# A change to a kernel

A Trainium2 kernel in Tile. Each change is traced through the code before it is run; then its result is given, and at the end why.

## The inputs

From the reference program:

~~~python
D_MODEL = 1024
BATCH = 1
SEQ = 1024
DEPTH = 1
GRID_W = 64
CTX_LEN = 256
EPS = 1e-6
CONV_W = 4
N_BRANCH = 3
S5_WIDTH = D_MODEL // 2
S5_GROUP = 16
S5_GROUPS = S5_WIDTH // S5_GROUP
S5_STATE = 64
M2_HEAD_DIM = 64
M2_INNER = D_MODEL
M2_HEADS = M2_INNER // M2_HEAD_DIM
M2_GROUPS = 4
M2_HPG = M2_HEADS // M2_GROUPS
M2_STATE = 64
M2_CHUNK = 128
M2_CONV_DIM = M2_INNER + 2 * M2_GROUPS * M2_STATE
LRU_WIDTH = D_MODEL // 2
LRU_BLOCKS = 8
LRU_BLOCK = LRU_WIDTH // LRU_BLOCKS
LRU_C = 8.0
N_EXPERTS = 16
CAPACITY = 2
D_EXPERT = D_MODEL
D_IN = S5_WIDTH + M2_INNER + M2_CONV_DIM + 2 * M2_HEADS + 2 * LRU_WIDTH + N_BRANCH * D_MODEL
kernel_name = 'hybrid_s5_ssd_rglru_ecmoe_diffusion'
~~~

The reference program's inputs, by name, type and shape:

~~~text
x: float32 [1, 1024, 1024]
c: float32 [1, 1024]
ctx: float32 [1, 256, 1024]
c_ctx: float32 [1024]
w_mod: float32 [1, 1024, 6144]
b_mod: float32 [1, 6144]
norm1_g: float32 [1, 1024]
norm2_g: float32 [1, 1024]
w_in: float32 [1, 1024, 7200]
s5_lam_re: float32 [1, 2, 32, 64]
s5_lam_im: float32 [1, 2, 32, 64]
s5_log_step: float32 [1, 2, 32]
s5_b_re: float32 [1, 2, 32, 64, 16]
s5_b_im: float32 [1, 2, 32, 64, 16]
s5_c_re: float32 [1, 2, 32, 16, 64]
s5_c_im: float32 [1, 2, 32, 16, 64]
s5_d: float32 [1, 512]
s5_w_glu: float32 [1, 512, 2048]
m2_conv_w: float32 [1, 4, 1536]
m2_conv_b: float32 [1, 1536]
m2_dt_bias: float32 [1, 2, 16]
m2_a_log: float32 [1, 2, 16]
m2_d: float32 [1, 16]
m2_norm_g: float32 [1, 1024]
m2_w_out: float32 [1, 1024, 1024]
lru_conv_w: float32 [1, 4, 512]
lru_conv_b: float32 [1, 512]
lru_w_a: float32 [1, 2, 8, 64, 64]
lru_b_a: float32 [1, 2, 512]
lru_w_x: float32 [1, 2, 8, 64, 64]
lru_b_x: float32 [1, 2, 512]
lru_lam: float32 [1, 2, 512]
lru_w_out: float32 [1, 512, 1024]
w_o: float32 [1, 1024, 1024]
moe_w_router: float32 [1, 1024, 16]
moe_w1: float32 [1, 16, 1024, 1024]
moe_w3: float32 [1, 16, 1024, 1024]
moe_w2: float32 [1, 16, 1024, 1024]
final_norm_g: float32 [1024]
~~~

## The kernel

This version passes the check below. Parts that the changes do not touch are left out, as marked.

~~~python
import math
from contextlib import ExitStack
import concourse.bass as bass
import concourse.tile as tile
from concourse import mybir
from concourse._compat import with_exitstack
F32 = mybir.dt.float32
F32R = mybir.dt.float32r
U32 = mybir.dt.uint32
I32 = mybir.dt.int32
AF = mybir.ActivationFunctionType
ALU = mybir.AluOpType
AX = mybir.AxisListType
PSUM = bass.MemoryType.PSUM
DRAM = bass.MemoryType.DRAM
P = 128
D = 1024
KC = 8
S = 1024
SC = 256
ST = S + SC
EPS = 1e-6
WPRI = 1500
T5B = 7
ERAW = 26
S5B = {"Pm": 1, "Gt": 2, "co": 1, "si": 1, "rho": 1, "M": 2}
TWO_PI = 2.0 * math.pi
INV_2PI = 1.0 / TWO_PI
MAGIC = 1.5 * 2.0 ** 23
RC1 = 6.28125
RC2 = TWO_PI - RC1
OFF_U, OFF_Z, OFF_XBC, OFF_DT, OFF_XL, OFF_GL, OFF_G = 0, 512, 1536, 3072, 3104, 3616, 4128
def dap(t, off, dims):
    return bass.AP(tensor=t.tensor, offset=t.offset + off, ap=[list(d) for d in dims])
@with_exitstack
def backbone(ctx: ExitStack, tc: tile.TileContext, I, out, dbg=None, stop=None):
    nc = tc.nc
    V, A, G, T, Y = nc.vector, nc.scalar, nc.gpsimd, nc.tensor, nc.sync
    def emit(name, t, dt=F32):
        if dbg is None:
            return
        shape = tuple(t.shape)
        o = nc.dram_tensor("dbg_" + name, shape, dt, kind="ExternalOutput").ap()
        Y.dma_start(o, t)
        dbg.append("dbg_" + name)
    cp = ctx.enter_context(tc.tile_pool(name="const", bufs=1))
    dr = ctx.enter_context(tc.tile_pool(name="dram", bufs=1, space=DRAM))
    wstack = ctx.enter_context(ExitStack())
    wp = wstack.enter_context(tc.tile_pool(name="wp", bufs=2))
    psstack = ctx.enter_context(ExitStack())
    psp = psstack.enter_context(tc.tile_pool(name="psp", bufs=1, space=PSUM, reuse_waits="tile"))
    bankh = [lambda nm: psp.tile([P, 512], F32, tag="b", name=nm, bufs=5)]
    def bank(name):
        return bankh[0](name)
    def pbank(name):
        return psp.tile([P, 512], F32, tag="pp", name=name, bufs=3)
    ident = cp.tile([P, P], F32, name="ident")
    jp = cp.tile([P, P], F32, name="jp")
    G.iota(jp, pattern=[[1, P]], base=0, channel_multiplier=-1, allow_small_or_imprecise_dtypes=True)
    V.tensor_scalar(ident, jp, 0.0, None, op0=ALU.is_equal)
    mle = cp.tile([P, P], F32, name="mle")
    V.tensor_scalar(mle, jp, 0.0, None, op0=ALU.is_ge)
    mge = cp.tile([P, P], F32, name="mge")
    V.tensor_scalar(mge, jp, 0.0, None, op0=ALU.is_le)
    ones = cp.tile([P, P], F32, name="ones")
    V.memset(ones, 1.0)
    epsc = cp.tile([P, 1], F32, name="epsc")
    V.memset(epsc, EPS)
    hstack = ExitStack()
    hp = hstack.enter_context(tc.tile_pool(name="hp", bufs=1))
    hxh = hp.tile([P, KC, S], F32R, name="hxh")
    hxl = hp.tile([P, KC, S], F32R, name="hxl")
    cstack = ExitStack()
    hcp = cstack.enter_context(tc.tile_pool(name="hcp", bufs=1, reuse_waits="tile"))
    hch = hcp.tile([P, KC, SC], F32R, name="hch")
    hcl = hcp.tile([P, KC, SC], F32R, name="hcl")
    pcols = cp.tile([P, P], F32, name="pcols")
    ccols = cp.tile([P, 64], F32, name="ccols")
    with tc.tile_pool(name="pq", bufs=1, reuse_waits="tile") as pq:
        prow = pq.tile([P, P], F32, name="prow")
        PC = {}
        at = 0
        G.memset(prow, 0.0)
        for nm, src, n in (("b_mod", I["b_mod"], 48), ("n1g", I["norm1_g"], 8), ("m2g", I["m2_norm_g"], 8),
                           ("m2cb", I["m2_conv_b"], 12), ("lcb", I["lru_conv_b"], 4),                            ("lba", I["lru_b_a"], 8), ("lbx", I["lru_b_x"], 8), ("llam", I["lru_lam"], 8)):
# ... lines 86 to 88 left out
        crow = pq.tile([64, P], F32, name="crow")
# ... lines 90 to 95 left out
        V.tensor_copy(ccols, pb[:, P:P + 64])
    def pc(nm, k):
        return pcols[:, PC[nm] + k:PC[nm] + k + 1]
    with tc.tile_pool(name="p0", bufs=1, reuse_waits="tile") as p0:
        craw = p0.tile([P, KC, 2], F32, name="craw")
        Y.dma_start(craw[:, :, 0], dap(I["c"], 0, [[KC, P], [1, KC]]))
        Y.dma_start(craw[:, :, 1], dap(I["c_ctx"], 0, [[KC, P], [1, KC]]))
        scc = cp.tile([P, KC, 2], F32, name="scc")
        A.activation(scc, craw, AF.Silu)
        ss = p0.tile([P, 10], F32, name="ss")
        xhT = [p0.tile([P, ST], F32, name=f"xhT{k}") for k in range(KC)]
        xts = []
        for i in range(10):
            xt = p0.tile([P, D], F32, tag="xt", name=f"xt{i}", bufs=5)
# ... lines 110 to 112 left out
            jk = p0.tile([P, D], mybir.dt.bfloat16, tag="jk", name=f"jk{i}", bufs=1)
            A.activation(jk, xt, AF.Square, accum_out=ss[:, i:i + 1])
            v = p0.tile([P, 4], F32, tag="v", name=f"v{i}", bufs=3)
# ... lines 116 to 134 left out
        pm = bank("pm")
        for j in range(KC):
            wm = p0.tile([P, 2048], F32, tag="wm", name=f"wm{j}", bufs=2)
# ... lines 138 to 140 left out
        mrow = p0.tile([2, 2048], F32, tag="wm", name="mrow", bufs=2)
# ... lines 142 to 148 left out
        modT = p0.tile([P, 16, 2], F32, name="modT")
        V.tensor_add(modT, pmt[:, 0:32].rearrange("p (k e) -> p k e", e=2),
                     pcols[:, PC["b_mod"]:PC["b_mod"] + 16][:, :, None].to_broadcast([P, 16, 2]))
        gs = p0.tile([P, 8, 2], F32, name="gs")
# ... lines 153 to 164 left out
    def load_w(src, ld, col, m, nk, nm):
        with tc.high_priority(offset=WPRI):
            raw = wp.tile([P, nk, m], F32, tag="raw", name="raw_" + nm, bufs=3)
            Y.dma_start(raw, dap(src, col, [[ld, P], [P * ld, nk], [1, m]]))
            hi = wp.tile([P, nk, m], F32R, tag="whi", name="whi_" + nm, bufs=2)
            lo = wp.tile([P, nk, m], F32R, tag="wlo", name="wlo_" + nm, bufs=2)
            A.copy(hi, raw)
            V.tensor_sub(lo, raw, hi.bitcast(F32))
        return hi, lo
    def mm3(ps, wh, wl, xh, xl, nk, first=True, last=True):
        for k in range(nk):
            T.matmul(ps, wh(k), xh(k), start=(first and k == 0), stop=False)
            T.matmul(ps, wh(k), xl(k), start=False, stop=False)
            T.matmul(ps, wl(k), xh(k), start=False, stop=(last and k == nk - 1))
    def proj(col, m, joint, nm, evac):
        hi, lo = load_w(I["w_in"], 7200, col, m, KC, nm)
        chunks = [(0, 512, hxh, hxl, 0), (512, 512, hxh, hxl, 512)]
        if joint:
            chunks.append((1024, 256, hch, hcl, 0))
        for (t0, n, xh, xl, s0) in chunks:
            ps = pbank(f"pj_{nm}_{t0}")
            mm3(ps[:m, :n], lambda k: hi[:, k, :], lambda k: lo[:, k, :], lambda k: xh[:, k, s0:s0 + n], lambda k: xl[:, k, s0:s0 + n], KC)
            with tc.high_priority(offset=WPRI):
                evac(ps, t0, n)
    s5_dram = dr.tile([4, P, S], F32, name="s5_dram")
    xcd = [dr.tile([P, 1283], F32, name=f"xcd{t}") for t in range(4)]
    gld = [dr.tile([P, S], F32, name=f"gld{t}") for t in range(4)]
    xbcd = [dr.tile([P, 2, S], F32, name=f"xbcd{t}") for t in range(4)]
    bcd = [dr.tile([P, 2, S], F32, name=f"bcd{t}") for t in range(4)]
    dt = cp.tile([P, 320], F32, name="dt")
    xed = dr.tile([10, P, 4, 512], F32, name="xed")
    btd = dr.tile([10, P, 256], F32, name="btd")
    szd = [dr.tile([P, 2, S], F32, name=f"szd{t}") for t in range(4)]
    dtb = cp.tile([32, 1], F32, name="dtb")
    Y.dma_start(dtb, dap(I["m2_dt_bias"], 0, [[1, 32], [1, 1]]))
    with tc.tile_pool(name="p1", bufs=1, reuse_waits="tile") as p1:
        NT = 19
        lam = p1.tile([P, 2, 32], F32, name="lam")
        pl = bank("pl")
        for e, nm in enumerate(("s5_lam_re", "s5_lam_im")):
            ln = p1.tile([32, 2, 64], F32, tag="ln", name=f"ln{e}", bufs=2)
# ... lines 206 to 208 left out
        step = p1.tile([P, 32], F32, name="step")
# ... lines 210 to 212 left out
        arai = p1.tile([P, 2, 32], F32, name="arai")
        V.tensor_mul(arai, lam, step[:, None, :].to_broadcast([P, 2, 32]))
        a8 = p1.tile([P, 2, 32], F32, name="a8")
        V.tensor_scalar(a8, arai, 8.0, None, op0=ALU.mult)
        nA = p1.tile([P, NT], F32, name="nA")
# ... lines 218 to 225 left out
        nJ = p1.tile([P, 160], F32, name="nJ")
# ... lines 227 to 230 left out
        pidx = p1.tile([64, 4], F32, name="pidx")
        G.iota(pidx[:, 0:1], pattern=[[1, 1]], base=0, channel_multiplier=1, allow_small_or_imprecise_dtypes=True)
        par = p1.tile([64, 2], F32, name="par")
# ... lines 234 to 238 left out
        eye16 = p1.tile([64, 16], F32, name="eye16")
        V.reduce_sum(eye16, ident[0:64, 0:64].rearrange("p (g o) -> p o g", o=16), axis=AX.X)
        d16 = p1.tile([64, 8], F32, name="d16")
        Y.dma_start(d16, dap(I["s5_d"], 0, [[1, 64], [64, 8]]))
        def sincos(ang, tmp, co, si):
            V.tensor_scalar(tmp, ang, INV_2PI, MAGIC, op0=ALU.mult, op1=ALU.add)
            V.tensor_scalar(tmp, tmp, MAGIC, None, op0=ALU.subtract)
            V.scalar_tensor_tensor(ang, tmp, -RC1, ang, op0=ALU.mult, op1=ALU.add)
            V.scalar_tensor_tensor(ang, tmp, -RC2, ang, op0=ALU.mult, op1=ALU.add)
            V.tensor_scalar(ang, ang, -math.pi, math.pi, op0=ALU.max, op1=ALU.min)
            A.activation(si, ang, AF.Sin)
            A.activation(tmp, ang, AF.Sin, scale=0.5)
            A.activation(tmp, tmp, AF.Square)
            V.tensor_scalar(co, tmp, -2.0, 1.0, op0=ALU.mult, op1=ALU.add)
        pw = p1.tile([P, 2, 32, NT], F32, name="pw")
        if True:
            shp = [P, 32, NT]
            q5 = lambda nm, n: p1.tile([P, 640], F32, tag="tt", name=nm, bufs=4)[:, 0:n]
            q4 = lambda nm, n: p1.tile([P, 512], F32, tag="td", name=nm, bufs=5)[:, 0:n]
# ... lines 258 to 283 left out
            cB = p1.tile([P, 3, 32, 16], F32, name="cB")
# ... lines 285 to 298 left out
            Cn = p1.tile([P, 2, 512], F32, name="Cn")
            for e, nm in enumerate(("s5_c_re", "s5_c_im")):
                cb_ = bank(f"cb{e}")
                for b in range(4):
                    ct_ = p1.tile([P, 2, 64], F32, tag="ln", name=f"cld{e}{b}", bufs=2)
# ... lines 304 to 307 left out
        ud = [dr.tile([P, 640], F32, name=f"ud{c}") for c in range(8)]
        yd = [dr.tile([P, 4, P], F32, name=f"yd{c}") for c in range(8)]
        def u_proj(ctile):
            u = p1.tile([P, 8, 160], F32, tag="ac", name=f"ush{ctile}", bufs=3)
            def ev(ps, t0, n):
                if t0 < S:
                    h = t0 // 512
                    A.copy(u[:, :, 32 + h:160:2], ps.rearrange("p (t w) -> p t w", w=64))
                else:
                    A.copy(u[:, :, 0:32], ps[:, :n].rearrange("p (c t) -> p t c", t=8))
            proj(OFF_U + ctile * P, P, True, f"u{ctile}", ev)
            for g in range(8):
                Y.dma_start(dap(ud[2 * ctile + g // 4], (g % 4) * 160 + 7 * 16 * 640, [[640, 16], [-16 * 640, 8], [1, 160]]), u[16 * g:16 * g + 16])
        rd = [dr.tile([64, 240], F32, name=f"rd{h}") for h in range(8)]
        st5 = {}
        def s5_tab(hb):
# ... lines 324 to 326 left out
            t5 = lambda nm, n=640: p1.tile([P, n], F32, tag="tt", name=f"{nm}{hb}", bufs=4)
# ... lines 328 to 330 left out
            co = p1.tile(sh3, F32, tag="co", name=f"co{hb}", bufs=S5B["co"])
            si = p1.tile(sh3, F32, tag="si", name=f"si{hb}", bufs=S5B["si"])
            V.tensor_mul(ang, a8[:, 1, gsl, None].to_broadcast(sh3), nJ[:, None, :].to_broadcast(sh3))
            sincos(ang, tmp, co, si)
            mc = p1.tile([P, 4, 32], F32, tag="mc", name=f"mc{hb}", bufs=1)
# ... lines 336 to 339 left out
            rho = p1.tile([P, 4, P], F32, tag="rho", name=f"rho{hb}", bufs=S5B["rho"])
            r8 = p1.tile([P, 4], F32, tag="r8", name=f"r8{hb}", bufs=2)
# ... lines 342 to 351 left out
            PT = [t5("pta"), t5("ptb")]
# ... lines 353 to 359 left out
            Pm = p1.tile([P, 2, 4, P], F32, tag="Pm", name=f"Pm{hb}", bufs=S5B["Pm"])
# ... lines 361 to 370 left out
            Gt = p1.tile([P, 2, 4, 144], F32, tag="Gt", name=f"Gt{hb}", bufs=S5B["Gt"])
# ... lines 372 to 389 left out
            rsb = p1.tile([64, 240], F32, tag="rsb", name=f"rsb{hb}", bufs=2)
# ... lines 391 to 399 left out
            M = p1.tile([P, 4, P], F32, tag="M", name=f"M{hb}", bufs=S5B["M"])
# ... lines 401 to 403 left out
        def s5_dat(hb):
            ctile, half = divmod(hb, 2)
            t5 = lambda nm, n=512: p1.tile([P, n], F32, tag="td", name=f"{nm}{hb}", bufs=5)
            co, si, rho, Pm, Gt, M = st5.pop(hb)
            U = p1.tile([P, 641], F32, tag="U", name=f"U{hb}", bufs=2)
# ... lines 409 to 414 left out
            fin = p1.tile([P, 2, 4], F32, tag="fin", name=f"fin{hb}", bufs=2)
            ta = p1.tile([P, 2, 4, 32], F32, tag="ta", name=f"ta{hb}", bufs=1)
# ... lines 417 to 434 left out
            W = [t5("wa"), t5("wb")]
# ... lines 436 to 461 left out
            ys = p1.tile([P, 4, P], F32, tag="td", name=f"ys{hb}", bufs=5)
            A.copy(ys, yp)
            Y.dma_start(yd[hb], ys)
            if half == 1:
                yl = p1.tile([P, 8, P], F32, tag="ac", name=f"yl{ctile}", bufs=3)
                for g in range(8):
                    Y.dma_start(yl[16 * g:16 * g + 16], dap(yd[2 * ctile + g // 4], (g % 4) * P, [[512, 16], [16 * 512, 8], [1, P]]))
                yn = p1.tile([P, S], F32, tag="ac", name=f"yn{ctile}", bufs=3)
                A.activation(yn.rearrange("p (h t w) -> p t w h", h=2, t=8), yl.rearrange("p t (w h) -> p t w h", h=2), AF.Gelu_apprx_tanh)
                Y.dma_start(s5_dram[ctile], yn)
        def conv_proj(col, wcol, bias, nm, func, dst, tok=None):
            xp = p1.tile([P, 1286], F32, tag="xp", name="xp_" + nm, bufs=2)
            G.memset(xp[:, 0:2], 0.0)
            G.memset(xp[:, 1026:1029], 0.0)
            G.memset(xp[:, 1285:1286], 0.0)
            def ev(ps, t0, n):
                o = 2 + t0 if t0 < S else 1029
                A.copy(xp[:, o:o + n], ps[:, :n])
            proj(col, P, True, nm, ev)
            ac = p1.tile([P, 1283], F32, tag="ac", name="ac_" + nm, bufs=3)
# ... lines 482 to 492 left out
            for (c0, n) in ((8, 2), (0, 4), (4, 4)):
# ... lines 494 to 497 left out
                ts_ = p1.tile([P, 512], F32, tag="td", name=f"ts_{nm}{c0}", bufs=5)
# ... lines 499 to 504 left out
        def xl_task(t):
            conv_proj(OFF_XL + t * P, lambda k: ccols[:, 48 + 4 * k + t:49 + 4 * k + t], pc("lcb", t), f"xl{t}", None, lambda ac: Y.dma_start(xcd[t], ac))
        def gl_task(t):
            def ev(ps, t0, n):
                gt = p1.tile([P, 512], F32, tag="td", name=f"gt{t}_{t0}", bufs=5)
                A.activation(gt, ps, AF.Gelu_apprx_tanh)
                Y.dma_start(gld[t][:, t0:t0 + n], gt)
            proj(OFF_GL + t * P, P, False, f"gl{t}", ev)
        def xb_store(t, ac):
            if t < 8:
                Y.dma_start(xbcd[t // 2][:, t % 2, :], ac[:, 0:S])
                return
            for gg in range(2):
                for cpy in range(2):
                    Y.dma_start(bcd[2 * (t % 2) + gg][64 * cpy:64 * cpy + 64, (t - 8) // 2, :], ac[64 * gg:64 * gg + 64, 0:S])
        def xb_task(t):
            conv_proj(OFF_XBC + t * P, lambda k: ccols[:, 12 * k + t:12 * k + t + 1], pc("m2cb", t), f"xb{t}", AF.Silu, lambda ac: xb_store(t, ac), t)
        def dt_task():
            dtT = p1.tile([32, ST], F32, tag="ac", name="dtT", bufs=3)
            def dt_ev(ps, t0, n):
                A.activation(dtT[:, t0:t0 + n], ps[:32, :n], AF.Identity, bias=dtb)
            proj(OFF_DT, 32, True, "dt", dt_ev)
            pd = bank("pd")
            for c in range(10):
                T.transpose(pd[:, c * 32:c * 32 + 32], dtT[:, c * P:(c + 1) * P], ident[:32, :32])
            V.tensor_copy(dt, pd[:, 0:320])
        tasks = [lambda t=t: xb_task(t) for t in (8, 10, 0, 1, 2, 3, 9, 11, 4, 5, 6, 7)]
        tasks += [lambda t=t: xl_task(t) for t in range(4)] + [lambda t=t: gl_task(t) for t in range(4)]
        s5_tab(0)
        for ctile in range(4):
            u_proj(ctile)
        dt_task()
        for hb in range(8):
            if hb < 7:
                s5_tab(hb + 1)
            s5_dat(hb)
            n = 3 if hb < 4 else 2
            for _ in range(n):
                if tasks:
                    tasks.pop(0)()
        for t in tasks:
            t()
    if dbg is not None:
        emit("s5", s5_dram)
    cstack.close()
    def softplus(x, n, pool, nm):
        t = [pool.tile([P, n], F32, tag=f"sp{q}", name=f"sp{q}_{nm}", bufs=1) for q in range(3)]
        A.activation(t[0], x, AF.Abs)
        A.activation(t[0], t[0], AF.Exp, scale=-1.0)
        V.tensor_scalar(t[1], t[0], 2.0, None, op0=ALU.add)
        V.reciprocal(t[1], t[1])
        V.tensor_mul(t[0], t[0], t[1])
        V.tensor_mul(t[1], t[0], t[0])
        V.tensor_scalar(t[2], t[1], 1.0 / 15.0, None, op0=ALU.mult)
        for q in (13, 11, 9, 7, 5, 3):
            V.scalar_tensor_tensor(t[2], t[2], 1.0 / q, t[1], op0=ALU.add, op1=ALU.mult)
        V.scalar_tensor_tensor(t[2], t[2], 1.0, t[0], op0=ALU.add, op1=ALU.mult)
        V.tensor_scalar(t[1], x, 0.0, None, op0=ALU.max)
        V.scalar_tensor_tensor(x, t[2], 2.0, t[1], op0=ALU.mult, op1=ALU.add)
    lru_dram = dr.tile([4, P, S], F32, name="lru_dram")
    modd = dr.tile([4, D], F32, name="modd")
    m2_dram = [dr.tile([P, 2, S], F32, name=f"m2_dram{g}") for g in range(4)]
    rowsd = dr.tile([4, 2, 4, S], F32, name="rowsd")
    rbd = dr.tile([1, S], F32, name="rbd")
    with tc.tile_pool(name="p2", bufs=1, reuse_waits="tile") as p2:
        n3 = [P, 10, 2, 16]
        softplus(dt, 320, p2, "d")
        dtv = dt.rearrange("p (c d h) -> p c d h", c=10, d=2)
        arow = p2.tile([P, 32], F32, name="arow")
        Y.dma_start(arow, dap(I["m2_a_log"], 0, [[0, P], [1, 32]]))
        A.activation(arow, arow, AF.Exp)
        la = p2.tile(n3, F32, name="la")
        V.scalar_tensor_tensor(la.rearrange("p c d h -> p c (d h)"), dt.rearrange("p (c e) -> p c e", c=10), -1.0,
                               arow[:, None, :].to_broadcast([P, 10, 32]), op0=ALU.mult, op1=ALU.mult)
        lf = la.rearrange("p c d h -> p (c d h)")
        pA = bank("pA")
        T.matmul(pA[:, 0:320], mle, lf, start=True, stop=True)
        pT = bank("pT")
        T.matmul(pT[:, 0:320], ones, lf, start=True, stop=True)
        pB = bank("pB")
        T.matmul(pB[:, 0:320], mge, lf, start=True, stop=True)
        XA = p2.tile(n3, F32, name="XA")
        for d, pp_ in ((0, pA), (1, pB)):
            V.tensor_copy(XA[:, :, d], pp_[:, 0:320].rearrange("p (c d h) -> p c d h", c=10, d=2)[:, :, d])
        At = p2.tile(n3, F32, name="At")
        V.tensor_copy(At.rearrange("p c d h -> p (c d h)"), pT[:, 0:320])
        dtd = p2.tile(n3, F32, name="dtd")
        V.tensor_sub(dtd, At, XA)
        V.tensor_scalar(dtd, dtd, 0.0, None, op0=ALU.min)
        A.activation(dtd, dtd, AF.Exp)
        V.tensor_mul(dtd, dtd, dtv)
        decS = p2.tile([P, 10, 16], F32, name="decS")
        A.activation(decS[0:64, 0:2], At[0:64, 8:10, 0], AF.Exp)
# ... lines 598 to 600 left out
        rw = p2.tile([32, S], F32, tag="Sn", name="rw", bufs=2)
        for h in range(2):
            pr_ = bank(f"prw{h}")
            for q in range(4):
                T.transpose(pr_[0:32, q * P:(q + 1) * P], XA[:, 4 * h + q].rearrange("p d h -> p (d h)"), ident)
            V.tensor_copy(rw[:, h * 512:(h + 1) * 512], pr_[0:32, :])
        for d in range(2):
            Y.dma_start(dap(rowsd, d * 4 * S, [[8 * S, 4], [S, 4], [1, S]]), rw[16 * d:16 * d + 16])
        Dc = p2.tile([P, 8], F32, name="Dc")
        for hh in range(2):
            Y.dma_start(Dc[64 * hh:64 * hh + 64, :], dap(I["m2_d"], hh, [[0, 64], [2, 8]]))
        ssum = p2.tile([P, S], F32, name="ssum")
        cf = lambda k: (8, 9)[k] if k < 2 else k - 2
        cb = lambda k: (9, 8)[k] if k < 2 else 9 - k
        def states():
            Sp = None
            v16 = lambda t: t.rearrange("p (h e) -> p h e", h=16)
            for k in range(9):
                st = [bank(f"st{k}_{q}") for q in range(2)]
                for d, c in ((0, cf(k)), (1, cb(k))):
                    xk = p2.tile([P, 1280], F32, tag="xk", name=f"xk{k}{d}", bufs=3)
                    Y.dma_start(xk[:, 0:D].rearrange("p (g e) -> p g e", g=4), xed[c][:, :, 0:256])
                    Y.dma_start(xk[:, D:D + 256], btd[c])
                    xd = p2.tile([P, D], F32, tag="xd", name=f"xd{k}{d}", bufs=2)
                    G.tensor_mul(v16(xd), v16(xk[:, 0:D]), dtd[:, c, d, :, None].to_broadcast([P, 16, 64]))
                    for g in range(4):
                        T.matmul(st[g // 2][64 * d:64 * d + 64, (g % 2) * 256:(g % 2 + 1) * 256],
                                 xk[:, D + 64 * g:D + 64 * g + 64], xd[:, 256 * g:256 * g + 256], start=True, stop=True)
                Sn = p2.tile([P, D], F32, tag="Sn", name=f"Sn{k}", bufs=2)
                if k > 0:
                    V.tensor_mul(v16(Sn), v16(Sp), decS[:, k, :, None].to_broadcast([P, 16, 64]))
                for q in range(2):
                    sl = slice(q * 512, (q + 1) * 512)
                    if k == 0:
                        V.tensor_copy(Sn[:, sl], st[q])
                    else:
                        V.tensor_add(Sn[:, sl], Sn[:, sl], st[q])
                if k > 0:
                    Y.dma_start(xed[cf(k + 1)][0:64, :, 256:512], Sn[0:64].rearrange("p (g e) -> p g e", g=4))
                    Y.dma_start(xed[cb(k + 1)][64:128, :, 256:512], Sn[64:128].rearrange("p (g e) -> p g e", g=4))
                Sp = Sn
        def z_task(t):
            def ev(ps, t0, n):
                zt = p2.tile([P, 512], F32, tag="zt", name=f"zt{t}{t0}", bufs=2)
                A.activation(zt, ps, AF.Silu)
                Y.dma_start(szd[t // 2][:, t % 2, t0:t0 + n], zt)
            proj(OFF_Z + t * P, P, False, f"z{t}", ev)
        yps = {}
        def chunk(g, c):
            q0 = c * P
            xe = p2.tile([P, 512], F32, tag="xe", name=f"xe{g}{c}", bufs=3)
            Y.dma_start(xe, xed[c][:, g, :])
            bc_ = p2.tile([P, 2, P], F32, tag="bc", name=f"bc{g}{c}", bufs=3)
            Y.dma_start(bc_, bcd[g][:, :, q0:q0 + P])
            Bc, Cd = bc_[0:64, 0, :], bc_[:, 1, :]
            rowb = p2.tile([P, 2, 4, P], F32, tag="rowb", name=f"rowb{g}{c}", bufs=3)
            Y.dma_start(rowb.rearrange("p d h q -> p (d h) q"), dap(rowsd, g * 8 * S + q0, [[0, P], [S, 8], [1, P]]))
            dec = p2.tile([P, 4, P], F32, tag="dec", name=f"dec{g}{c}", bufs=2)
            for d in range(2):
                A.activation(dec[64 * d:64 * d + 64], rowb[64 * d:64 * d + 64, d], AF.Exp)
            pcb = bank(f"pcb{g}{c}")
            T.matmul(pcb[:, 0:P], Bc, Cd[0:64, :], start=True, stop=True)
            CB = p2.tile([P, 2, P], F32, tag="CB", name=f"CB{g}{c}", bufs=2)
            V.tensor_mul(CB[:, 0], pcb[:, 0:P], mle)
            V.tensor_mul(CB[:, 1], pcb[:, 0:P], mge)
            for d in range(2):
                for h in range(4):
                    V.tensor_scalar(rowb[:, d, h], rowb[:, d, h], XA[:, c, d, 4 * g + h:4 * g + h + 1], 0.0, op0=ALU.subtract, op1=ALU.min)
            A.activation(rowb, rowb, AF.Exp)
            for d in range(2):
                for h in range(4):
                    V.scalar_tensor_tensor(rowb[:, d, h], rowb[:, d, h], dtv[:, c, d, 4 * g + h:4 * g + h + 1], CB[:, d], op0=ALU.mult, op1=ALU.mult)
            G.tensor_mul(dec, dec, Cd[:, None, :].to_broadcast([P, 4, P]))
            if c % 4 == 0:
                for t in range(2):
                    yps[t] = bank(f"yps{g}{c}{t}")
            for t in range(2):
                for hh in range(2):
                    h = 2 * t + hh
                    o_ = yps[t][64 * hh:64 * hh + 64, (c % 4) * P:(c % 4 + 1) * P]
                    xh_ = xe[:, h * 64:(h + 1) * 64]
                    T.matmul(o_, xh_, rowb[:, 0, h], start=True, stop=False)
                    T.matmul(o_, xh_, rowb[:, 1, h], start=False, stop=False)
                    T.matmul(o_, xe[:, 256 + h * 64:256 + (h + 1) * 64], dec[:, h], start=False, stop=True)
            if c % 4 == 3:
                cs = slice((c // 4) * 512, (c // 4 + 1) * 512)
                xq = p2.tile([P, 2, 512], F32, tag="xq", name=f"xq{g}{c}", bufs=1)
                Y.dma_start(xq, xbcd[g][:, :, cs])
                zq = p2.tile([P, 2, 512], F32, tag="zq", name=f"zq{g}{c}", bufs=1)
                Y.dma_start(zq, szd[g][:, :, cs])
                for t in range(2):
                    tt = 2 * g + t
                    V.scalar_tensor_tensor(xq[:, t], xq[:, t], Dc[:, tt:tt + 1], yps[t], op0=ALU.mult, op1=ALU.add)
                    V.tensor_mul(xq[:, t], xq[:, t], zq[:, t])
                    if tt == 0:
                        A.activation(ssum[:, cs], xq[:, t], AF.Square)
                    else:
                        A.activation(zq[:, t], xq[:, t], AF.Square)
                        G.tensor_add(ssum[:, cs], ssum[:, cs], zq[:, t])
                Y.dma_start(m2_dram[g][:, :, cs], xq)
        def mod_task(half):
            pm = bank(f"pm2_{half}")
            for j in range(KC):
                for q in range(2):
                    wm = p2.tile([P, 1024], F32, tag="wm2", name=f"wm{half}{j}{q}", bufs=2)
                    Y.dma_start(wm, dap(I["w_mod"], j * 6 * D + 2 * D + half * 2 * D + q * D, [[KC * 6 * D, P], [1, 1024]]))
                    for n in range(2):
                        r = 32 * (2 * q + n)
                        T.matmul(pm[r:r + 1, :], scc[:, j, 0:1], wm[:, n * 512:(n + 1) * 512], start=(j == 0), stop=(j == KC - 1))
            for n in range(4):
                mr = p2.tile([P, 512], F32, tag="mr", name=f"mr{half}{n}", bufs=1)
                r = slice(32 * n, 32 * n + 1)
                Y.dma_start(mr[r], dap(I["b_mod"], 2 * D + half * 2 * D + n * 512, [[1, 1], [1, 512]]))
                V.tensor_add(mr[r], mr[r], pm[r, :])
                Y.dma_start(dap(modd, half * 2 * D + n * 512, [[1, 1], [1, 512]]), mr[r])
        states()
        z_task(0)
        z_task(1)
        mod_task(0)
        for g in range(4):
            for c in range(8):
                chunk(g, c)
                if c in (1, 4) and g < 3:
                    z_task(2 * g + 2 + (c == 4))
            if g == 1:
                mod_task(1)
        rbc = p2.tile([P, S], F32, tag="xd", name="rbc", bufs=2)
        for h in range(2):
            pr_ = bank(f"rb{h}")
            T.matmul(pr_, ones, ssum[:, h * 512:(h + 1) * 512], start=True, stop=True)
            sl = rbc[:, h * 512:(h + 1) * 512]
            V.tensor_scalar(sl, pr_, 1.0 / D, EPS, op0=ALU.mult, op1=ALU.add)
        A.activation(rbc, rbc, AF.Sqrt)
        V.reciprocal(rbc, rbc)
        Y.dma_start(rbd, rbc[0:1, :])
    if dbg is not None:
        [emit(f"m2{g}", m2_dram[g]) for g in range(4)]; emit("rbc", rbd)
    if stop == "p2":
        hstack.close()
        return
    mgd = [dr.tile([KC, P, S], F32, name=f"mgd{i}") for i in range(2)]
    mstack = ExitStack()
    def load_y(pool, src, n, scale=None):
        hi, lo = [], []
        for k in range(n):
            raw = pool.tile([P, S], F32, tag="mg", name="yraw", bufs=2)
            Y.dma_start(raw, src[k])
            if scale is not None:
                V.tensor_scalar(raw, raw, scale(k), None, op0=ALU.mult)
            a = pool.tile([P, S], F32R, name=f"yhi{k}")
            b = pool.tile([P, S], F32R, name=f"ylo{k}")
            A.copy(a, raw)
            V.tensor_sub(b, raw, a.bitcast(F32))
            hi.append(a)
            lo.append(b)
        return hi, lo
    def sigm(pool, ps, nm):
        t = pool.tile([P, 512], F32, tag="sg", name=nm, bufs=3)
        A.activation(t, ps, AF.Sigmoid)
        return t
    def branch(pool, src, n, w, wcols, gate, nm, prev, done, scale=None, rbc=None, hook=None):
        hi, lo = load_y(pool, src, n, scale)
        for d in range(KC):
            if hook is not None:
                hook(d)
            ws = [load_w(w, wcols, c0 + d * P, P, n, f"{nm}{d}_{c0}") for c0 in range(0, wcols, D)]
            gw = load_w(I["w_in"], 7200, OFF_G + gate * D + d * P, P, KC, f"{nm}g{d}")
            mg = pool.tile([P, S], F32, tag="mg", name=f"mg{nm}{d}", bufs=2)
            if prev is not None:
                Y.dma_start(mg, prev[d])
            for h in range(2):
                sl = slice(h * 512, (h + 1) * 512)
                po = []
                for q, (wh, wl) in enumerate(ws):
                    ps = bank(f"bo{nm}{d}{h}{q}")
                    mm3(ps, lambda k: wh[:, k, :], lambda k: wl[:, k, :], lambda k: hi[k][:, sl], lambda k: lo[k][:, sl], n)
                    po.append(ps)
                pg = pbank(f"bg{nm}{d}{h}")
                mm3(pg, lambda k: gw[0][:, k, :], lambda k: gw[1][:, k, :], lambda k: hxh[:, k, sl], lambda k: hxl[:, k, sl], KC)
                with tc.high_priority(offset=WPRI):
                    sg = sigm(pool, pg, "sgg")
                    if len(po) == 2:
                        s2 = sigm(pool, po[1], "sgl")
                        V.tensor_mul(s2, s2, po[0])
                        V.tensor_mul(mg[:, sl], s2, sg)
                    else:
                        if rbc is not None:
                            G.tensor_mul(sg, sg, rbc[:, sl])
                        V.tensor_mul(sg, sg, po[0])
                        V.tensor_add(mg[:, sl], mg[:, sl], sg)
            done(d, mg)
    with tc.tile_pool(name="p3a", bufs=1, reuse_waits="tile") as p3a:
        lsp = p3a.tile([P, 8], F32, name="lsp")
        V.tensor_scalar(lsp, pcols[:, PC["llam"]:PC["llam"] + 8], -1.0, None, op0=ALU.mult)
        softplus(lsp, 8, p3a, "l")
        lsc = p3a.tile([P, 2, 8], F32, name="lsc")
        V.tensor_scalar(lsc[:, 0], lsp, -8.0, None, op0=ALU.mult)
        V.tensor_scalar(lsc[:, 1], lsp, 8.0, None, op0=ALU.mult)
        SQE = math.sqrt(EPS)
        def lru_tile(t):
            lt = lambda nm, b=1: p3a.tile([P, 1283], F32, tag=nm, name=f"{nm}{t}", bufs=b)
            xc = lt("lxc")
            Y.dma_start(xc, xcd[t])
            lw = p3a.tile([P, 2, 2, P], F32, tag="lw", name=f"lw{t}", bufs=1)
            G.memset(lw, 0.0)
            for e, nm in enumerate(("lru_w_a", "lru_w_x")):
                for hh in range(2):
                    Y.dma_start(lw[64 * hh:64 * hh + 64, e, :, 64 * hh:64 * hh + 64],
                                dap(I[nm], (2 * t + hh) * 4096, [[64, 64], [8 * 4096, 2], [1, 64]]))
            hs = None
            for d in range(2):
                r, ig = lt("lr"), lt("li")
                G.memset(r[:, 1024:1027], 0.0)
                G.memset(ig[:, 1024:1027], 0.0)
                for e, (dst, bn) in enumerate(((r, "lba"), (ig, "lbx"))):
                    for (t0, n) in ((0, 512), (512, 512), (1027, 256)):
                        ps = bank(f"lps{t}{d}{e}{t0}")
                        T.matmul(ps[:, :n], lw[:, e, d, :], xc[:, t0:t0 + n], start=True, stop=True)
                        A.activation(dst[:, t0:t0 + n], ps[:, :n], AF.Sigmoid, bias=pc(bn, 4 * d + t))
                a, q = lt("la"), lt("lq")
                A.activation(a, r, AF.Exp, scale=lsc[:, 0, 4 * d + t:4 * d + t + 1])
                A.activation(r, r, AF.Tanh, scale=lsc[:, 1, 4 * d + t:4 * d + t + 1])
                V.tensor_mul(q, a, a)
                V.scalar_tensor_tensor(q, q, 1.0, r, op0=ALU.add, op1=ALU.mult)
                A.activation(q, q, AF.Sqrt)
                V.tensor_mul(ig, ig, xc)
                V.scalar_tensor_tensor(ig, q, SQE, ig, op0=ALU.max, op1=ALU.mult)
                if d == 0:
                    V.tensor_tensor_scan(q[:, 1027:1283], a[:, 1027:1283], ig[:, 1027:1283], 0.0, op0=ALU.mult, op1=ALU.add)
                    hs = p3a.tile([P, S], F32, tag="lh", name=f"lh{t}", bufs=1)
                    V.tensor_tensor_scan(hs, a[:, 0:S], ig[:, 0:S], q[:, 1282:1283], op0=ALU.mult, op1=ALU.add)
                else:
                    V.tensor_tensor_scan(q[:, 1027:1283][:, ::-1], a[:, 1027:1283][:, ::-1], ig[:, 1027:1283][:, ::-1], 0.0, op0=ALU.mult, op1=ALU.add)
                    V.tensor_tensor_scan(q[:, 0:S][:, ::-1], a[:, 0:S][:, ::-1], ig[:, 0:S][:, ::-1], q[:, 1027:1028], op0=ALU.mult, op1=ALU.add)
                    V.tensor_add(hs, hs, q[:, 0:S])
                    gl = a[:, 0:S]
                    Y.dma_start(gl, gld[t])
                    V.tensor_mul(hs, hs, gl)
                    Y.dma_start(lru_dram[t], hs)
        branch(p3a, s5_dram, 4, I["s5_w_glu"], 2 * D, 0, "s", None, lambda d, mg: Y.dma_start(mgd[0][d], mg),
               hook=lambda d: lru_tile(d // 2) if d % 2 == 0 else None)
    if dbg is not None:
        emit("lru", lru_dram)
    with tc.tile_pool(name="p3b", bufs=1, reuse_waits="tile") as p3b:
        rbc = p3b.tile([P, S], F32, name="rbc3")
        Y.dma_start(rbc, dap(rbd, 0, [[0, P], [1, S]]))
        branch(p3b, [m2_dram[k // 2][:, k % 2, :] for k in range(8)], 8, I["m2_w_out"], D, 1, "m", mgd[0], lambda d, mg: Y.dma_start(mgd[1][d], mg), scale=lambda k: pc("m2g", k), rbc=rbc)
    mp = tc.alloc_tile_pool(name="mp", bufs=1, reuse_waits="tile", side="right")
    ms = []
    def mdone(d, mg):
        a = mp.tile([P, S], F32R, name=f"mhi{d}")
        b = mp.tile([P, S], F32R, name=f"mlo{d}")
        A.copy(a, mg)
        V.tensor_sub(b, mg, a.bitcast(F32))
        ms.append((a, b))
        if dbg is not None:
            emit(f"merged{d}", mg)
    with tc.tile_pool(name="p3c", bufs=1, reuse_waits="tile") as p3c:
        branch(p3c, lru_dram, 4, I["lru_w_out"], D, 2, "l", mgd[1], mdone)
    hstack.close()
    wstack.close()
    accd = dr.tile([S, D], F32, name="accd")
    h2d = dr.tile([S, D], F32, name="h2d")
    rp = ctx.enter_context(tc.tile_pool(name="rp", bufs=1, reuse_waits="tile"))
    affT = rp.tile([16, S], F32, name="affT")
    def rstd_of(ssq, v):
        V.tensor_scalar(v[:, 0:1], ssq, 1.0 / D, EPS, op0=ALU.mult, op1=ALU.add)
        A.activation(v[:, 1:2], v[:, 0:1], AF.Sqrt)
        V.reciprocal(v[:, 2:3], v[:, 1:2])
        V.tensor_mul(v[:, 3:4], v[:, 2:3], v[:, 2:3])
        V.tensor_mul(v[:, 3:4], v[:, 3:4], v[:, 0:1])
        V.tensor_scalar(v[:, 3:4], v[:, 3:4], -0.5, 1.5, op0=ALU.mult, op1=ALU.add)
        V.tensor_mul(v[:, 2:3], v[:, 2:3], v[:, 3:4])
        return v[:, 2:3]
    with tc.tile_pool(name="p4", bufs=1, reuse_waits="tile") as p4:
        def split4(src, nm):
            raw = p4.tile([P, D], F32, tag="raw4", name="r_" + nm, bufs=3)
            Y.dma_start(raw, src)
            a = p4.tile([P, D], F32R, tag="hl4", name="h_" + nm, bufs=16)
            b = p4.tile([P, D], F32R, tag="hl4", name="l_" + nm, bufs=16)
            A.copy(a, raw)
            V.tensor_sub(b, raw, a.bitcast(F32))
            return a, b
        wo = []
        for k in range(KC):
            wo.append(split4(dap(I["w_o"], k * P * D, [[D, P], [1, D]]), f"wo{k}"))
        bc = {}
        for nm, r in (("m2", 0), ("m3", 1), ("m4", 2)):
            t = p4.tile([P, D], F32, name="bc_" + nm)
            Y.dma_start(t, dap(modd, r * D, [[0, P], [1, D]]))
            bc[nm] = t
        g2 = p4.tile([P, D], F32, tag="raw4", name="g2", bufs=3)
        Y.dma_start(g2, dap(I["norm2_g"], 0, [[0, P], [1, D]]))
        V.scalar_tensor_tensor(bc["m4"], bc["m4"], 1.0, g2, op0=ALU.add, op1=ALU.mult)
        wr = p4.tile([P, KC, 16], F32, name="wr")
        Y.dma_start(wr, dap(I["moe_w_router"], 0, [[16, P], [16 * P, KC], [1, 16]]))
        for i in range(8):
            xr = p4.tile([P, D], F32, tag="xr", name=f"xr{i}", bufs=2)
            xi = p4.tile([P, D], F32, tag="raw4", name=f"xi{i}", bufs=3)
# ... lines 900 to 909 left out
            v = p4.tile([P, 5], F32, tag="v4", name=f"v4{i}", bufs=2)
            h2 = p4.tile([P, D], F32, tag="h2", name=f"h2{i}", bufs=2)
# ... lines 912 to 916 left out
            h2T = p4.tile([P, D], F32, tag="h2T", name=f"h2T{i}", bufs=1)
# ... lines 918 to 926 left out
            sm = p4.tile([P, 20], F32, tag="sm", name=f"sm{i}", bufs=2)
# ... lines 928 to 937 left out
    wts = rp.tile([16, P], F32, name="wts")
    idu = rp.tile([16, P], U32, name="idu")
    idf = rp.tile([16, P], F32, name="idf")
    idx = rp.tile([P, 16], I32, name="idx")
    wtT = rp.tile([P, 16], F32, name="wtT")
    for r in range(16):
        sl = slice(8 * r, 8 * r + 8)
# ... lines 945 to 957 left out
    with tc.tile_pool(name="p5", bufs=1, reuse_waits="tile") as p5:
        m5 = p5.tile([P, D], F32, name="m5")
        Y.dma_start(m5, dap(modd, 3 * D, [[0, P], [1, D]]))
        fg = p5.tile([P, D], F32, name="fg")
        Y.dma_start(fg, dap(I["final_norm_g"], 0, [[0, P], [1, D]]))
        def wload(src, e, j, nm):
            raw = p5.tile([P, D], F32, tag="eraw", name=f"er_{nm}{e}_{j}", bufs=ERAW)
            Y.dma_start(raw, dap(src, e * D * D + j * D, [[KC * D, P], [1, D]]))
            a = p5.tile([P, D], F32R, tag="ehi", name=f"eh_{nm}{e}_{j}", bufs=4)
            b = p5.tile([P, D], F32R, tag="elo", name=f"el_{nm}{e}_{j}", bufs=4)
            A.copy(a, raw)
            (G if j % 4 == 3 else V).tensor_sub(b, raw, a.bitcast(F32))
            return a, b
        def tsplit(src, nm):
            a = p5.tile([P, KC, P], F32R, tag="thi", name="th_" + nm, bufs=2)
            b = p5.tile([P, KC, P], F32R, tag="tlo", name="tl_" + nm, bufs=2)
            sv = src.rearrange("s (p j) -> s j p", j=KC)
            for n in range(2):
                tb = bank(f"tb_{nm}{n}")
                for q in range(4):
                    T.transpose(tb[:, q * P:(q + 1) * P], sv[:, 4 * n + q, :], ident)
                tv = tb.rearrange("p (q s) -> p q s", q=4)
                A.copy(a[:, 4 * n:4 * n + 4], tv)
                V.tensor_sub(b[:, 4 * n:4 * n + 4], tv, a[:, 4 * n:4 * n + 4].bitcast(F32))
            return a, b
        def mm_e(pss, X, src, e, nm):
            for j in range(KC):
                a, b = wload(src, e, j, nm)
                for n in range(2):
                    sl = slice(n * 512, (n + 1) * 512)
                    T.matmul(pss[n], X[0][:, j, :], a[:, sl], start=(j == 0), stop=False)
                    T.matmul(pss[n], X[1][:, j, :], a[:, sl], start=False, stop=False)
                    T.matmul(pss[n], X[0][:, j, :], b[:, sl], start=False, stop=(j == KC - 1))
        def stage_a(e):
            xs = p5.tile([P, D], F32, tag="xs", name=f"xs{e}", bufs=2)
            G.indirect_dma_start(out=xs, out_offset=None, in_=h2d[:, :],
                                 in_offset=bass.IndirectOffsetOnAxis(ap=idx[:, e:e + 1], axis=0))
            X = tsplit(xs, f"x{e}")
            h1 = [psp5.tile([P, 512], F32, tag="h1", name=f"h1_{e}{n}", bufs=2) for n in range(2)]
            mm_e(h1, X, I["moe_w1"], e, "w1")
            h3 = [psp5.tile([P, 512], F32, tag="h3", name=f"h3_{e}{n}", bufs=2) for n in range(2)]
            mm_e(h3, X, I["moe_w3"], e, "w3")
            hid = p5.tile([P, D], F32, tag="hid", name=f"hid{e}", bufs=2)
# ... lines 1001 to 1005 left out
        def stage_b(e, hid):
            X = tsplit(hid, f"h{e}")
            py = [psp5.tile([P, 512], F32, tag="py", name=f"py_{e}{n}", bufs=2) for n in range(2)]
            mm_e(py, X, I["moe_w2"], e, "w2")
            ys = p5.tile([P, D], F32, tag="ysm", name=f"ysm{e}", bufs=2)
            for n in range(2):
                sl = slice(n * 512, (n + 1) * 512)
                V.scalar_tensor_tensor(ys[:, sl], py[n], wtT[:, e:e + 1], m5[:, sl], op0=ALU.mult, op1=ALU.mult)
            G.indirect_dma_start(out=accd[:, :], out_offset=bass.IndirectOffsetOnAxis(ap=idx[:, e:e + 1], axis=0),
                                 in_=ys, in_offset=None, compute_op=ALU.add)
        psstack.close()
        psp5 = tc.alloc_tile_pool(name="psp5", bufs=1, space=PSUM, reuse_waits="tile")
        bankh[0] = lambda nm: psp5.tile([P, 512], F32, tag="tb", name=nm, bufs=2)
        prev = None
# ... lines 1020 to 1026 left out
        for i in range(8):
            t = p5.tile([P, D], F32, tag="eraw", name=f"fx{i}", bufs=ERAW)
            Y.dma_start(t, accd[i * P:(i + 1) * P, :])
            o = p5.tile([P, D], F32, tag="xs", name=f"fo{i}", bufs=2)
            v = p5.tile([P, 5], F32, tag="v5", name=f"v5{i}", bufs=4)
# ... lines 1032 to 1035 left out
_INS = ['x', 'c', 'ctx', 'c_ctx', 'w_mod', 'b_mod', 'norm1_g', 'norm2_g', 'w_in', 's5_lam_re', 's5_lam_im', 's5_log_step', 's5_b_re', 's5_b_im', 's5_c_re', 's5_c_im', 's5_d', 's5_w_glu', 'm2_conv_w', 'm2_conv_b', 'm2_dt_bias', 'm2_a_log', 'm2_d', 'm2_norm_g', 'm2_w_out', 'lru_conv_w', 'lru_conv_b', 'lru_w_a', 'lru_b_a', 'lru_w_x', 'lru_b_x', 'lru_lam', 'lru_w_out', 'w_o', 'moe_w_router', 'moe_w1', 'moe_w3', 'moe_w2', 'final_norm_g']
def build(inputs, dbg=None, stop=None):
# ... lines 1038 to 1040 left out
    arrays, I = {}, {}
    for name in _INS:
        a = np.ascontiguousarray(inputs[name])
        arrays[f"in_{name}_dram"] = a
        I[name] = nc.dram_tensor(f"in_{name}_dram", a.shape, mybir.dt.from_np(a.dtype), kind="ExternalInput").ap()
    out = nc.dram_tensor("out_0_dram", (1, S, D), F32, kind="ExternalOutput").ap()
    with tile.TileContext(nc, schedule_with_timeline_sim=True) as tc:
        backbone(tc, I, out, dbg=dbg, stop=stop)
    return nc, arrays
def kernel(**inputs):
    from concourse.bass_utils import run_bass_kernel_spmd
    nc, arrays = build(inputs)
    r = run_bass_kernel_spmd(nc, [arrays], core_ids=[0])
    return r.results[0]["out_0_dram"]
~~~

## The check

Each version is built for the chip and then run in the instruction-level simulator with its race detector on. The run must end, and the outputs must be finite and agree with the reference within bounds. A version can fail by a data race, a semaphore race, a deadlock, NaN or inf, wrong values, a read of memory that it has not written, or a refusal by the build. The simulator fills memory that was never written with NaN and refuses most reads of bytes that still belong to an earlier tile. Tile gives a tile its slot at its first write; tiles of one tag take their slots in the order in which the code first writes them, while other ready work may be reordered; a deadlock over slots is found when the kernel is built.

## Change 1, to the kernel above

~~~diff
--- before.py
+++ after.py
@@ -23,6 +23,8 @@
 WPRI = 1500
 T5B = 7
 ERAW = 26
+FMAX = 3.0e38
+FMIN = 1.2e-38
 S5B = {"Pm": 1, "Gt": 2, "co": 1, "si": 1, "rho": 1, "M": 2}
 TWO_PI = 2.0 * math.pi
 INV_2PI = 1.0 / TWO_PI
@@ -566,6 +568,7 @@
     m2_dram = [dr.tile([P, 2, S], F32, name=f"m2_dram{g}") for g in range(4)]
     rowsd = dr.tile([4, 2, 4, S], F32, name="rowsd")
     rbd = dr.tile([1, S], F32, name="rbd")
+    gmd = [dr.tile([P, S], F32, name=f"gmd{d}") for d in range(KC)]
     with tc.tile_pool(name="p2", bufs=1, reuse_waits="tile") as p2:
         n3 = [P, 10, 2, 16]
         softplus(dt, 320, p2, "d")
@@ -586,6 +589,11 @@
         XA = p2.tile(n3, F32, name="XA")
         for d, pp_ in ((0, pA), (1, pB)):
             V.tensor_copy(XA[:, :, d], pp_[:, 0:320].rearrange("p (c d h) -> p c d h", c=10, d=2)[:, :, d])
+        XL = p2.tile(n3, F32, name="XL")
+        xlf = XL.rearrange("p c d h -> p (c d h)")
+        V.tensor_scalar(xlf, dt, FMIN, None, op0=ALU.max)
+        A.activation(xlf, xlf, AF.Ln)
+        V.tensor_sub(XL, XA, XL)
         At = p2.tile(n3, F32, name="At")
         V.tensor_copy(At.rearrange("p c d h -> p (c d h)"), pT[:, 0:320])
         dtd = p2.tile(n3, F32, name="dtd")
@@ -641,10 +649,16 @@
                 Sp = Sn
         def z_task(t):
             def ev(ps, t0, n):
-                zt = p2.tile([P, 512], F32, tag="zt", name=f"zt{t}{t0}", bufs=2)
+                zt = p2.tile([P, 512], F32, tag="zt", name=f"zt{t}{t0}", bufs=3)
                 A.activation(zt, ps, AF.Silu)
                 Y.dma_start(szd[t // 2][:, t % 2, t0:t0 + n], zt)
             proj(OFF_Z + t * P, P, False, f"z{t}", ev)
+        def gate_task(d):
+            def ev(ps, t0, n):
+                zt = p2.tile([P, 512], F32, tag="zt", name=f"gz{d}{t0}", bufs=3)
+                A.activation(zt, ps, AF.Sigmoid)
+                Y.dma_start(gmd[d][:, t0:t0 + n], zt)
+            proj(OFF_G + D + d * P, P, False, f"gm{d}", ev)
         yps = {}
         def chunk(g, c):
             q0 = c * P
@@ -663,13 +677,11 @@
             CB = p2.tile([P, 2, P], F32, tag="CB", name=f"CB{g}{c}", bufs=2)
             V.tensor_mul(CB[:, 0], pcb[:, 0:P], mle)
             V.tensor_mul(CB[:, 1], pcb[:, 0:P], mge)
-            for d in range(2):
-                for h in range(4):
-                    V.tensor_scalar(rowb[:, d, h], rowb[:, d, h], XA[:, c, d, 4 * g + h:4 * g + h + 1], 0.0, op0=ALU.subtract, op1=ALU.min)
+            V.tensor_sub(rowb, rowb, XL[:, c, :, 4 * g:4 * g + 4, None].to_broadcast([P, 2, 4, P]))
             A.activation(rowb, rowb, AF.Exp)
             for d in range(2):
-                for h in range(4):
-                    V.scalar_tensor_tensor(rowb[:, d, h], rowb[:, d, h], dtv[:, c, d, 4 * g + h:4 * g + h + 1], CB[:, d], op0=ALU.mult, op1=ALU.mult)
+                V.scalar_tensor_tensor(rowb[:, d], rowb[:, d], FMAX, CB[:, d, None, :].to_broadcast([P, 4, P]), op0=ALU.min, op1=ALU.mult)
+            G.tensor_add(rowb[:, 0], rowb[:, 0], rowb[:, 1])
             G.tensor_mul(dec, dec, Cd[:, None, :].to_broadcast([P, 4, P]))
             if c % 4 == 0:
                 for t in range(2):
@@ -680,7 +692,6 @@
                     o_ = yps[t][64 * hh:64 * hh + 64, (c % 4) * P:(c % 4 + 1) * P]
                     xh_ = xe[:, h * 64:(h + 1) * 64]
                     T.matmul(o_, xh_, rowb[:, 0, h], start=True, stop=False)
-                    T.matmul(o_, xh_, rowb[:, 1, h], start=False, stop=False)
                     T.matmul(o_, xe[:, 256 + h * 64:256 + (h + 1) * 64], dec[:, h], start=False, stop=True)
             if c % 4 == 3:
                 cs = slice((c // 4) * 512, (c // 4 + 1) * 512)
@@ -698,32 +709,18 @@
                         A.activation(zq[:, t], xq[:, t], AF.Square)
                         G.tensor_add(ssum[:, cs], ssum[:, cs], zq[:, t])
                 Y.dma_start(m2_dram[g][:, :, cs], xq)
-        def mod_task(half):
-            pm = bank(f"pm2_{half}")
-            for j in range(KC):
-                for q in range(2):
-                    wm = p2.tile([P, 1024], F32, tag="wm2", name=f"wm{half}{j}{q}", bufs=2)
-                    Y.dma_start(wm, dap(I["w_mod"], j * 6 * D + 2 * D + half * 2 * D + q * D, [[KC * 6 * D, P], [1, 1024]]))
-                    for n in range(2):
-                        r = 32 * (2 * q + n)
-                        T.matmul(pm[r:r + 1, :], scc[:, j, 0:1], wm[:, n * 512:(n + 1) * 512], start=(j == 0), stop=(j == KC - 1))
-            for n in range(4):
-                mr = p2.tile([P, 512], F32, tag="mr", name=f"mr{half}{n}", bufs=1)
-                r = slice(32 * n, 32 * n + 1)
-                Y.dma_start(mr[r], dap(I["b_mod"], 2 * D + half * 2 * D + n * 512, [[1, 1], [1, 512]]))
-                V.tensor_add(mr[r], mr[r], pm[r, :])
-                Y.dma_start(dap(modd, half * 2 * D + n * 512, [[1, 1], [1, 512]]), mr[r])
         states()
         z_task(0)
         z_task(1)
-        mod_task(0)
+        fill = []
+        for g in range(3):
+            fill += [lambda t=2 * g + 2: z_task(t), lambda d=2 * g: gate_task(d), lambda t=2 * g + 3: z_task(t), lambda d=2 * g + 1: gate_task(d)]
+        fill += [lambda: gate_task(6), lambda: gate_task(7)]
         for g in range(4):
             for c in range(8):
                 chunk(g, c)
-                if c in (1, 4) and g < 3:
-                    z_task(2 * g + 2 + (c == 4))
-            if g == 1:
-                mod_task(1)
+                if c % 2 == 0 and fill:
+                    fill.pop(0)()
         rbc = p2.tile([P, S], F32, tag="xd", name="rbc", bufs=2)
         for h in range(2):
             pr_ = bank(f"rb{h}")
@@ -758,13 +755,17 @@
         t = pool.tile([P, 512], F32, tag="sg", name=nm, bufs=3)
         A.activation(t, ps, AF.Sigmoid)
         return t
-    def branch(pool, src, n, w, wcols, gate, nm, prev, done, scale=None, rbc=None, hook=None):
+    def branch(pool, src, n, w, wcols, gate, nm, prev, done, scale=None, rbc=None, hook=None, gsrc=None):
         hi, lo = load_y(pool, src, n, scale)
         for d in range(KC):
             if hook is not None:
                 hook(d)
             ws = [load_w(w, wcols, c0 + d * P, P, n, f"{nm}{d}_{c0}") for c0 in range(0, wcols, D)]
-            gw = load_w(I["w_in"], 7200, OFF_G + gate * D + d * P, P, KC, f"{nm}g{d}")
+            if gsrc is None:
+                gw = load_w(I["w_in"], 7200, OFF_G + gate * D + d * P, P, KC, f"{nm}g{d}")
+            else:
+                gt = pool.tile([P, S], F32, tag="gt", name=f"gt{nm}{d}", bufs=2)
+                Y.dma_start(gt, gsrc[d])
             mg = pool.tile([P, S], F32, tag="mg", name=f"mg{nm}{d}", bufs=2)
             if prev is not None:
                 Y.dma_start(mg, prev[d])
@@ -775,10 +776,11 @@
                     ps = bank(f"bo{nm}{d}{h}{q}")
                     mm3(ps, lambda k: wh[:, k, :], lambda k: wl[:, k, :], lambda k: hi[k][:, sl], lambda k: lo[k][:, sl], n)
                     po.append(ps)
-                pg = pbank(f"bg{nm}{d}{h}")
-                mm3(pg, lambda k: gw[0][:, k, :], lambda k: gw[1][:, k, :], lambda k: hxh[:, k, sl], lambda k: hxl[:, k, sl], KC)
+                if gsrc is None:
+                    pg = pbank(f"bg{nm}{d}{h}")
+                    mm3(pg, lambda k: gw[0][:, k, :], lambda k: gw[1][:, k, :], lambda k: hxh[:, k, sl], lambda k: hxl[:, k, sl], KC)
                 with tc.high_priority(offset=WPRI):
-                    sg = sigm(pool, pg, "sgg")
+                    sg = sigm(pool, pg, "sgg") if gsrc is None else gt[:, sl]
                     if len(po) == 2:
                         s2 = sigm(pool, po[1], "sgl")
                         V.tensor_mul(s2, s2, po[0])
@@ -844,7 +846,23 @@
     with tc.tile_pool(name="p3b", bufs=1, reuse_waits="tile") as p3b:
         rbc = p3b.tile([P, S], F32, name="rbc3")
         Y.dma_start(rbc, dap(rbd, 0, [[0, P], [1, S]]))
-        branch(p3b, [m2_dram[k // 2][:, k % 2, :] for k in range(8)], 8, I["m2_w_out"], D, 1, "m", mgd[0], lambda d, mg: Y.dma_start(mgd[1][d], mg), scale=lambda k: pc("m2g", k), rbc=rbc)
+        pmr = [pbank(f"pmr{q}") for q in range(2)]
+        def mod_part(j):
+            for q in range(2):
+                wm = p3b.tile([P, 2048], F32, tag="wm2", name=f"wm{j}{q}", bufs=2)
+                Y.dma_start(wm, dap(I["w_mod"], j * 6 * D + 2 * D + q * 2 * D, [[KC * 6 * D, P], [1, 2048]]))
+                for n in range(4):
+                    T.matmul(pmr[q][32 * n:32 * n + 1, :], scc[:, j, 0:1], wm[:, n * 512:(n + 1) * 512], start=(j == 0), stop=(j == KC - 1))
+            if j < KC - 1:
+                return
+            for q in range(2):
+                for n in range(4):
+                    mr = p3b.tile([P, 512], F32, tag="mr", name=f"mr{q}{n}", bufs=1)
+                    r = slice(32 * n, 32 * n + 1)
+                    Y.dma_start(mr[r], dap(I["b_mod"], 2 * D + q * 2 * D + n * 512, [[1, 1], [1, 512]]))
+                    V.tensor_add(mr[r], mr[r], pmr[q][r, :])
+                    Y.dma_start(dap(modd, q * 2 * D + n * 512, [[1, 1], [1, 512]]), mr[r])
+        branch(p3b, [m2_dram[k // 2][:, k % 2, :] for k in range(8)], 8, I["m2_w_out"], D, 1, "m", mgd[0], lambda d, mg: Y.dma_start(mgd[1][d], mg), scale=lambda k: pc("m2g", k), rbc=rbc, hook=mod_part, gsrc=gmd)
     mp = tc.alloc_tile_pool(name="mp", bufs=1, reuse_waits="tile", side="right")
     ms = []
     def mdone(d, mg):
~~~

### Trace

**Step 1. Hunks in order.**
- Constants `FMAX = 3.0e38` and `FMIN = 1.2e-38`.
- Eight DRAM tiles `gmd[d]`, each [128, 1024].
- `XL` in p2, [128,10,2,16], made from `dt` and `XA`.
- Tag `zt` goes from 2 to 3 slots; new `gate_task(d)` uses `pp` banks and `wp` tags and writes `gmd`.
- `chunk`: eight subtracts become one `tensor_sub`, eight `scalar_tensor_tensor` become two, plus a Pool add; one matmul of three goes.
- `mod_task` leaves p2; a `fill` list paces z and gate tasks.
- `branch` gets `gsrc`, with tag `gt` (2 slots) in place of gate matmuls.
- p3b: two `pp` banks `pmr`, `mod_part(j)` as hook, tags `wm2` (2 x 8192 B) and `mr` (1 x 2048 B).

**Step 2. XL: written before read?** `softplus(dt, 320, p2, "d")` finishes `dt` earlier in the code. `xlf` is a flat view of `XL`: it takes max(dt, FMIN), then Ln, then `V.tensor_sub(XL, XA, XL)` gives XA - ln(dt). `XA` is filled for d=0 and d=1 just above. All 320 columns of XL are written. FMIN exceeds the smallest normal fp32 (about 1.175e-38), so Ln gets a positive normal number. The in-place subtract is element for element. Views of one tile carry Tile's dependencies.

**Step 3. The algebra in chunk.** Old weight: exp(min(row - XA, 0)) * dt * CB. New: exp(row - XA + ln dt) * CB. Where the mask is 1 the decay difference is at most zero apart from rounding, so dropping `min(.,0)` changes little. ln(dt) is moderate, so rounding in XL is of the order of that in the cumulative sums. The diagonal has mask 1 in both `mle` (q>=k) and `mge` (q<=k); both terms were summed before by two matmuls and are now summed by `G.tensor_add`. Linearity in the shared `xh_` makes one matmul equal.

**Step 4. Does a masked entry become NaN?** There row - XA may be large and positive, and exp may reach inf. The next instruction does min with 3.0e38 first, then multiplies by CB, which is exactly 0 there as a finite `pcb` times a 0 mask. 3.0e38 * 0 = 0. The immediate fits in fp32. Both halves d=0 and d=1 pass this line before the add. An inf may thus stand in `rowb` between two instructions; no printed line tests it there, but this is the least certain spot.

**Step 5. Operand shapes.** `XL[:, c, :, 4g:4g+4, None]` is [128,2,4,1], broadcast to free dims (16,2),(1,4),(0,128). The Trainium skill's page on DVE scalar operands, raw-bit mode and write accounting names the tensor_tensor layout as three 3-D patterns; with partitions carried separately, as the SBUF page says, three free dims fit. `CB[:, d, None, :]` broadcast to [128,4,128] has two free dims. The Pool add touches only SBUF, each core on its own partitions. All operands start at partition 0.

**Step 6. Order inside chunk.** `dec` activations read raw `rowb` on ACT before the subtract overwrites it; that WAR is traced by Tile. Subtract (DVE), Exp (ACT), min/mult (DVE), add (Pool), matmul (PE) each share `rowb`, so semaphores are generated. `rowb[:, 1]` now has its last reader in the Pool add.

**Step 7. PSUM groups of yps.** For c=0, hh=0: start=True writes partitions 0-63, columns 0-127; the dec matmul adds with stop=True. For c=1 the start clears bits in that bank and those quadrants, but c=0's group is already complete and its data stay. The remaining pair is still start then accumulate, up to c=3, where columns 384-511 complete the bank.

**Step 8. The fill list.** It has 3*4+2 = 14 entries, and there are 4*4 = 16 places for a pop. g=0: z2, gate0, z3, gate1 at c=0,2,4,6. `szd[1]` is first read at chunk(1,3), after both. g=1: z4 at c=0, z5 at c=4, read at (2,3). g=2: z6, z7, read at (3,3). Gates 6 and 7 pop at (3,0) and (3,2). Default arguments bind the loop values. All eight `gmd` tiles are written.

**Step 9. gate_task content.** Column OFF_G + D + d*128 equals the old OFF_G + gate*D + d*128 with gate=1. `joint=False` gives t0 = 0 and 512, so `gmd[d]` is full. `hxh` is open until after p3c. The `zt` tag has 3 slots under both names.

**Step 10. branch with gsrc.** `gt` is loaded from `gsrc[d]`, a DRAM tile written in p2, an ordering Tile traces. `sg = gt[:, sl]` is multiplied by `rbc`, then by `po[0]` (the only PSUM input), then added to `mg`. `wcols` = D gives len(po)=1, so `sigm` is never called in p3b. The sigmoid was applied once, in gate_task. The other two branches keep `gsrc=None`, and the conditional never touches `gt` there.

**Step 11. mod_part arithmetic.** Old row 32*(2q+n) covered columns half*2048 + q*1024 + n*512; new `pmr[q]` row 32n covers q*2048 + n*512, n=0..3: the same 4096 columns. Hook runs d=0..7; j=0 starts, j=7 stops and falls through to the evacuation. Each n is its own quadrant; the PSUM page of the Trainium skill limits the clear of a first matmul to the quadrants it writes, so the start for n=1 leaves n=0's bits. Across j only these matmuls write the two banks. `modd` is complete before p4, its first printed reader.

**Step 12. Can the pp slots deadlock?** Three slots; p3b takes two for the whole branch and calls `pbank` for nothing else. p3a's `bg` tiles precede and drain through `sigm`. p3c's first `bg` can take the third slot, and pmr's readers are written earlier in the code. `wm2`: the load for (1,0) waits on the four matmuls of (0,0), whose data come from an earlier load. The single `mr` slot cycles load, add, store. No cycle appears.

**Step 13. Space.** p2: +1280 +2048 -8192 -2048, a fall. p3b: rbc 4096, mg 8192, y splits 65536, gt 8192, wm2 16384, mr 2048 = 104448. With hp 65536 and wp 28672: 198656. Printed const tiles add about 4736: 203392. p3c holds mp 65536 + 32768 + 8192 + 6144 = 112640 over the same base, 8192 more than p3b, and unchanged. The limit of about 208 KiB is not reached. PSUM stays at 8 banks.

**Step 14. Weighing.** No fault was followed to the end. The riskiest new access is the unclamped Exp on `rowb`; it is closed by `FMAX, CB[...] op0=ALU.min, op1=ALU.mult` ahead of every matmul. Second is the long hold of `pmr`, closed by `gsrc=gmd` removing every other `pbank` call in p3b. The forecast is a pass, with a transient inf as the remaining doubt.

Verdict before the run: it passes the check (chance of passing: 83 in 100).

### Result

The version produced NaN or inf.

~~~text
NonfiniteError: dt.float32@rowb00_5041_set:[[1024, 128], [1, 1024]]_acted has 56216 nonfinite elements, 42.889404296875%
~~~

## Trying a fix

Step 4 named the inf and wrongly thought it harmless: the whole-tile Exp of chunk(0,0) leaves 56216 of 131072 rowb00 elements (42.889%) nonfinite, and the check looks before the FMAX min. The dropped min set it off. The bound must precede Exp; 80.0 spares the small ln(dt).

~~~diff
--- before.py
+++ after.py
@@ -679,4 +679,5 @@
             V.tensor_mul(CB[:, 1], pcb[:, 0:P], mge)
             V.tensor_sub(rowb, rowb, XL[:, c, :, 4 * g:4 * g + 4, None].to_broadcast([P, 2, 4, P]))
+            V.tensor_scalar(rowb, rowb, 80.0, None, op0=ALU.min)
             A.activation(rowb, rowb, AF.Exp)
             for d in range(2):
~~~

Exp of at most 80 is about 5.5e34, finite in fp32, and a zero in CB still cancels it. Unmasked exponents are ln(dt) plus a decay of at most about zero, so 80.0 leaves them alone. No tile or space is added. What remains is the rounding of XA - ln(dt), which can disturb the router's choice, and the later code of p3b, which the first fault may have hidden. A pass is likely. Chance of passing: 85 in 100.

The patched version passed the check.

The run confirms that bounding the argument at 80.0 removes the nonfinite values and that the rest of the change passes; the patched version was not run on a chip. The patch cures the overflow. It adds one Vector instruction on the whole tile in each of the 32 chunks. `FMAX` can no longer act, since exp(80) is below it. The code shows no other place to mend.

## Why change 1 failed

The deciding rule is that nonfinite intermediates fail: it comes from the check and the message. Before the change, `op0=ALU.subtract, op1=ALU.min` against 0.0 stood ahead of the Exp and bounded masked and unmasked entries alike.

On a chip, min with 3.0e38 and multiplication by 0 should give 0, so likely only the checker objects; that was not run.

The trace in hindsight. Step 4 reached the exact place and closed it wrongly. It said "An inf may thus stand in `rowb` between two instructions; no printed line tests it there". The check is not a line of the kernel, and it also looks at what this Exp writes into `rowb` on the way. The step let only the values that reach the matmul count.

Step 14 repeated this by saying the Exp is "closed by" `FMAX`, which runs after it. Step 3 weighed the loss of the min only "Where the mask is 1", although nearly half of the tile is masked.

The printed code showed that row - XA on masked entries is a sum of positive terms dt * exp(a_log) over up to 127 tokens. The presence of `FMAX` itself showed that an overflow was expected. A recount of the fill list, the PSUM banks and the space sums in steps 7, 8, 12 and 13 finds no error, and the patched version, which leaves those parts as they were, passed.

To carry over. When a change moves a clamp from before an Exp to after it, work out the largest argument on the masked entries too. Under a check that rejects inf on the way, a later min or zero mask does not save the version.
